# Two-layer hybrid network forward pass with streamed, split float32 weights

A Trainium2 kernel in Tile, and a series of changes to it. Each change is traced through the code, then its result is given.

`Weights` streams weight units in the fixed order of `stream_order`: at most four "raw" tiles are loaded by DMA, and `advance` splits each "s" unit into a high and a low half, kept in one "hl" tile. `min` gives each split to the least recently used entry of `self.rot`, plus the entries of a phase's own pool `hlx{n}` for units below `self.limit`. TensorE forms each product with a split unit as three matmuls into PSUM banks, drawn from the tags "acc" (4), "b" (2) and "c" (2). ScalarE and VectorE normalise, gate and update the residual `self.X`, and `run` goes through mixing and expert lookup for both layers, then feed-forward, recurrent and attention stages. Tile orders conflicting accesses by the order of the code, and a closed pool's memory passes on once its tiles are no longer accessed.

## The inputs

The reference program's inputs, by name, type and shape:

~~~text
x: float32 [1, 256, 1024]
c: float32 [1, 1024]
positions: int32 [1, 256]
norm1_g: float32 [2, 1024]
norm2_g: float32 [2, 1024]
w_ada: float32 [2, 1024, 6144]
b_ada: float32 [2, 6144]
w_in: float32 [2, 1024, 1792]
q_norm_g: float32 [2, 64]
k_norm_g: float32 [2, 64]
attn_sink: float32 [2, 8]
conv_w: float32 [2, 3, 256]
pool_w: float32 [2, 4, 64, 64]
pool_scale: float32 [2, 256]
w_out: float32 [2, 1024, 1024]
peer_wq: float32 [2, 1024, 2048]
peer_keys: float32 [2, 2, 128, 128]
peer_u: float32 [2, 16384, 1024]
peer_v: float32 [2, 16384, 1024]
ffn1_pre_g_2: float32 [2, 1024]
ffn1_w_gate_2: float32 [2, 1024, 2816]
ffn1_w_up_2: float32 [2, 1024, 2816]
ffn1_w_down_2: float32 [2, 2816, 1024]
ffn1_post_g_2: float32 [2, 1024]
mix_pre_g_2: float32 [2, 1024]
mix_post_g_2: float32 [2, 1024]
ffn2_pre_g_2: float32 [2, 1024]
ffn2_w_gate_2: float32 [2, 1024, 2816]
ffn2_w_up_2: float32 [2, 1024, 2816]
ffn2_w_down_2: float32 [2, 2816, 1024]
ffn2_post_g_2: float32 [2, 1024]
rg_w_in_2: float32 [1, 1024, 2688]
rg_conv_w_2: float32 [1, 4, 1344]
rg_conv_b_2: float32 [1, 1344]
rg_w_a_2: float32 [1, 16, 84, 84]
rg_b_a_2: float32 [1, 1344]
rg_w_x_2: float32 [1, 16, 84, 84]
rg_b_x_2: float32 [1, 1344]
rg_lambda_2: float32 [1, 1344]
rg_w_out_2: float32 [1, 1344, 1024]
kv_norm_g_2: float32 [1024]
w_kv_2: float32 [1024, 2048]
w_fgate_2: float32 [1024, 16]
b_fgate_2: float32 [16]
attn_w_q_2: float32 [1, 1024, 1024]
attn_w_o_2: float32 [1, 1024, 1024]
~~~

## The kernel

This version passes the check below. Parts that the changes do not touch are left out, as marked.

~~~python
from contextlib import ExitStack, contextmanager
import numpy as np
import concourse.bass as bass
import concourse.tile as tile
from concourse import mybir
F32 = mybir.dt.float32
F32R = mybir.dt.float32r
BF = mybir.dt.bfloat16
U32 = mybir.dt.uint32
I32 = mybir.dt.int32
AF = mybir.ActivationFunctionType
OP = mybir.AluOpType
AX = mybir.AxisListType
TCKW = dict(schedule_with_timeline_sim=False)
EPS = 1e-6
HL_MIX, SP_MIX, HL_B2, SP_B2, PRI = 3, 1, 3, 1, 150
HX_KV, HX_FF, HX_RG, HX_FA = 4, 5, 0, 3
NEG = -1e30
FF = 22
RB = 11
def _cols(v):
    v = np.asarray(v)
    return np.ascontiguousarray(v.reshape(-1, 128).T)
def _nblk(w):
    k, n = w.shape
    return w.reshape(k // 128, 128, n // 128, 128).transpose(2, 1, 0, 3).reshape(n // 128, 128, k)
def _pad_to(a, axis, n):
    w = [(0, 0)] * a.ndim
    w[axis] = (0, n - a.shape[axis])
    return np.pad(a, w)
def _blockdiag(w, n):
    nb, c, _ = w.shape
    out = np.zeros((n, n), w.dtype)
    for i in range(nb):
        out[i * c:(i + 1) * c, i * c:(i + 1) * c] = w[i]
    return out
def _band(n):
    lo = (128 * n) // 84 * 84
    hi = min(1344, -(-min(128 * n + 128, 1344) // 84) * 84)
    return list(range(lo // 128, (hi - 1) // 128 + 1))
BAND = [_band(n) for n in range(RB)]
BAND_POS = {}
# ... lines 43 to 45 left out
NBAND = len(BAND_POS)
VEC_SPEC = []
# ... lines 48 to 51 left out
VEC_SPEC += [("rgconv", 44), ("rgcb", 11), ("rgba", 11), ("rgbx", 11), ("rglam", 11), ("kvg", 8), ("bf", 1),
             ("cond", 8), ("inv", 1), ("eps", 1), ("eps4", 1)]
VOFF = {}
_o = 0
# ... lines 56 to 58 left out
NVEC = _o
CST_SPEC = [("ident", 128), ("ones", 128), ("iota", 128), ("rot", 128), ("bones", 128), ("blk2", 2),
            ("mask1", 512), ("causal", 256), ("rcnt", 512), ("sel", 16 * 128)]
COFF = {}
# ... lines 63 to 66 left out
NCST = _o
def _consts():
    c = np.zeros((128, NCST), np.float32)
    def put(name, a):
        o, w = COFF[name]
        c[:a.shape[0], o:o + w] = a
    put("ident", np.eye(128, dtype=np.float32))
    put("ones", np.ones((128, 128), np.float32))
    put("iota", np.tile(np.arange(128, dtype=np.float32), (128, 1)))
# ... lines 76 to 104 left out
def _layout(inp):
# ... lines 106 to 113 left out
    for l in range(2):
# ... lines 115 to 117 left out
        v[f"qg_{l}"] = np.tile(a["q_norm_g"][l], 2)[:, None]
        v[f"kg_{l}"] = np.tile(a["k_norm_g"][l], 2)[:, None]
        v[f"sink_{l}"] = np.tile(np.repeat(a["attn_sink"][l][hperm], 2)[None, :], (128, 1))
# ... lines 121 to 171 left out
def _interleave(main, side, after=0):
    out, s = [], 0
    n = len(main) - after
    for i, m in enumerate(main):
        out.append(m)
        want = 0 if i < after else (i - after + 1) * len(side) // n
        out += side[s:want]
        s = max(s, want)
    return out
def ada_part(l, part):
    return [("r", f"ada{l}", part * 8 + i) for i in range(8)]
def seq(name, n0, n1):
    return [("s", name, i) for i in range(n0, n1)]
def ffn_units(f, l):
    o = []
    for n in range(FF + 1):
        if n < FF:
            o += [("s", f"fg{f}{l}", n), ("s", f"fu{f}{l}", n)]
        if n > 1:
            o.append(("s", f"fd{f}{l}", n - 2))
    o.append(("s", f"fd{f}{l}", FF - 1))
    return o
def stream_order():
    o = ada_part(0, 1) + ada_part(0, 0)
    for l in range(2):
        rest = ada_part(l, 2) + ada_part(l, 4) + ada_part(l, 3)
        main = seq(f"win{l}", 0, 14) + seq(f"wout{l}", 4, 8) + seq(f"wout{l}", 0, 4)
        o += _interleave(main, rest, 4)
        o += seq(f"wq{l}", 0, 16) + seq(f"u{l}", 0, 128)
        o += seq(f"v{l}", 0, 66)
        side = ada_part(l, 5)
        if l == 0:
            side += ada_part(1, 1) + ada_part(1, 0)
        o += _interleave(seq(f"v{l}", 66, 128), side)
    o += ffn_units(1, 0)
    o += seq("rgin", 0, 22) + seq("rgout", 0, 11)
    o += ffn_units(2, 0)
    o += seq("wkvk", 0, 8) + seq("wkvv", 0, 8)
    o += ffn_units(1, 1)
    o += seq("awq", 0, 8) + seq("awo", 0, 8)
    o += ffn_units(2, 1)
    return o
class Weights:
    def __init__(self, nc, A, rawp, hlp, order):
        self.nc, self.A, self.rawp = nc, A, rawp
        self.base = self.rot = [[hlp, -1] for _ in range(3)]
        self.order = order
        self.pos = self.loaded = self.split = self.live = 0
        self.held = False
        self.ld, self.sp = 4, 2
        self.raw, self.hl = {}, {}
        self.hook = None
        self.extra, self.limit = [], 0
        self.pool_every = 0
    def load(self):
        while self.loaded < len(self.order) and self.live < self.ld:
            k, name, u = self.order[self.loaded]
            r = self.rawp.tile([128, 1024], F32, name="raw", tag="raw")
            self.nc.sync.dma_start(r, self.A[name][u])
            self.raw[self.loaded] = r
            self.loaded += 1
            self.live += 1
    def advance(self, upto):
        upto = min(upto, len(self.order) - 1)
        self.load()
        while self.split <= upto and self.split < self.loaded:
            i = self.split
            if self.order[i][0] == "s":
                r = self.raw.pop(i)
                rot = self.rot + self.extra if i < self.limit else self.rot
                e = min(rot, key=lambda e: e[1])
                e[1] = i
                t = e[0].tile([128, 2, 1024], F32R, name="hl", tag="hl")
                self.nc.scalar.copy(t[:, 0], r)
                e = self.nc.gpsimd if self.pool_every and i % self.pool_every == 0 else self.nc.vector
                e.tensor_tensor(t[:, 1], r, t[:, 0].bitcast(F32), op=OP.subtract)
                self.hl[i] = t
                self.live -= 1
                self.load()
            self.split += 1
    def get(self, name, u=None):
        if not name.startswith("ada"):
            self.hook()
        i = self.pos
        o = self.order[i]
        assert o[1] == name and (u is None or o[2] == u), (o, name, u)
        if self.held:
            self.held = False
            self.live -= 1
        self.advance(i + self.sp)
        self.pos += 1
        if o[0] == "r":
            self.held = True
            return self.raw.pop(i)
        return self.hl.pop(i)
    @contextmanager
    def phase(self, tc, prefixes, bufs):
        n = self.pos
        if prefixes[0] == "win" and n == 0:
            n = 16
        while n < len(self.order) and self.order[n][1].startswith(prefixes):
            n += 1
        with tc.tile_pool(name=f"hlx{n}", bufs=max(bufs, 1)) as p:
            self.extra, self.limit = [[p, self.split] for _ in range(bufs)], n
            yield
            self.extra, self.limit = [], 0
    def next_is(self, prefix):
        return self.pos < len(self.order) and self.order[self.pos][1].startswith(prefix)
class Kern:
    def __init__(self, ctx, tc, A, stop_after=None, dbg=None):
# ... lines 282 to 284 left out
        E = ctx.enter_context
        P = self.P = E(tc.tile_pool(name="pers", bufs=1))
        rawp = E(tc.tile_pool(name="raw", bufs=4))
        hlp = E(tc.tile_pool(name="hl", bufs=3))
        self.Hp = E(tc.tile_pool(name="H", bufs=2))
        self.ps = {k: E(tc.tile_pool(name="ps" + k, bufs=n, space=bass.MemoryType.PSUM))
                   for k, n in (("acc", 4), ("b", 2), ("c", 2))}
        self.ws = Weights(nc, A, rawp, hlp, stream_order())
        self.ws.hook = self.ada_side
        self.adap = None
        self.dum = P.tile([128, 1], F32, name="dum")
        self.adas = P.tile([128, 128], F32, name="adas")
        self.vecs = P.tile([128, NVEC], F32, name="vecs")
        nc.sync.dma_start(self.vecs, A["vecs"])
        o = COFF["rot"][0]
        self.cst = P.tile([128, o], F32, name="cst")
        self.X = P.tile([128, 8, 256], F32, name="X")
        self.mod = P.tile([128, 2, 48], F32, name="mod")
        self.cact = P.tile([128, 8], F32, name="cact")
        self.ck = P.tile([128, RB], F32, name="ck")
        self.cos = P.tile([128, 256], F32, name="cos")
        self.sin = P.tile([128, 256], F32, name="sin")
# ... lines 307 to 312 left out
        self.iotab = P.tile([128, 128], BF, name="iotab")
        nc.vector.tensor_copy(self.iotab, self.iota)
    def vec(self, name, i=None, n=1):
        o, w = VOFF[name]
        if i is None:
            return self.vecs[:, o:o + w]
        return self.vecs[:, o + i:o + i + n]
    def c(self, name):
        o, w = COFF[name]
        return self.cst[:, o:o + w]
    def cload(self, pool, name, shape=None, parts=128):
        o, w = COFF[name]
        t = pool.tile([parts, w], F32, name="c_" + name)
        self.nc.sync.dma_start(t, self.A["cst"][:parts, o:o + w])
        return t
    def bank(self, tag="b"):
        return self.ps[tag].tile([128, 512], F32, name="p" + tag, tag=tag)
    def bank2(self, tag="b"):
        return self.ps[tag].tile([128, 2, 256], F32, name="p" + tag, tag=tag)
    def mm3(self, out, w, c0, xh, xl, start, stop):
        mm = self.nc.tensor.matmul
        hi = w[:, 0, c0:c0 + 128]
        lo = w[:, 1, c0:c0 + 128]
        mm(out, hi, xh, start=start, stop=False, skip_group_check=True)
        mm(out, hi, xl, start=False, stop=False, skip_group_check=True)
        mm(out, lo, xh, start=False, stop=stop, skip_group_check=True)
    def pair(self, n0, n1, H, outb, kouter, kb=8):
        us = []
        if kouter:
            us = [self.ws.get(*n0), self.ws.get(*n1)]
            for k in range(kb):
                for i in range(2):
                    self.mm3(outb[:, i], us[i], k * 128, H[0][:, k], H[1][:, k], k == 0 and i == 0, k == kb - 1)
        else:
            for i, n in enumerate((n0, n1)):
                u = self.ws.get(*n)
                for k in range(kb):
                    self.mm3(outb[:, i], u, k * 128, H[0][:, k], H[1][:, k], k == 0, k == kb - 1)
    def group(self, names, H, outs, kb=8):
        us = [self.ws.get(*n) for n in names]
        for k in range(kb):
            for i, u in enumerate(us):
                self.mm3(outs[i // 2][:, i % 2], u, k * 128, H[0][:, k], H[1][:, k], k == 0 and i % 2 == 0,
                         k == kb - 1)
    def warm(self, func, after):
        self.nc.scalar.activation(self.dum, after, func, scale=0.0, bias=self.vec("eps"))
    def single(self, n, H, out, start=True, kb=8):
        u = self.ws.get(*n)
        for k in range(kb):
            self.mm3(out, u, k * 128, H[0][:, k], H[1][:, k], start and k == 0, k == kb - 1)
    def kstep(self, n, xh, xl, acc, first, last):
        u = self.ws.get(*n)
        for b in range(8):
            self.mm3(acc[b // 2][:, b % 2], u, b * 128, xh, xl, first and b % 2 == 0, last)
    def rstd_of(self, pool, terms, scale, eps, name="rstd"):
        nc = self.nc
        b = self.bank("c")
        for i, t in enumerate(terms):
            nc.tensor.matmul(b[:, :256], self.ones, t, start=(i == 0), stop=(i == len(terms) - 1))
        sd = pool.tile([128, 256], F32, name="sd", bufs=2)
        nc.scalar.activation(sd, b[:, :256], AF.Sqrt, scale=scale, bias=self.vec(eps))
        r = pool.tile([128, 256], F32, name=name, bufs=2)
        nc.vector.reciprocal(r, sd)
        return r
    def rstd_fast(self, pool, pieces, scale, eps):
        nc = self.nc
        sq = pool.tile([128, 8, 256], F32, name="sq")
        for i in range(4):
            nc.scalar.activation(sq[:, 2 * i:2 * i + 2], pieces[i], AF.Square)
        tt = nc.vector.tensor_tensor
        tt(sq[:, 0:2], sq[:, 0:2], sq[:, 2:4], op=OP.add)
        tt(sq[:, 0:2], sq[:, 0:2], sq[:, 4:6], op=OP.add)
        tt(sq[:, 0], sq[:, 0], sq[:, 1], op=OP.add)
        return self.rstd_of(pool, [sq[:, b] for b in (6, 7, 0)], scale, eps)
    def sumsq_x(self, pool):
        nc = self.nc
        sq = pool.tile([128, 8, 256], F32, name="sq")
        for i in range(2):
            nc.scalar.activation(sq[:, 4 * i:4 * i + 4], self.X[:, 4 * i:4 * i + 4], AF.Square)
        tt = nc.vector.tensor_tensor
        tt(sq[:, 0:4], sq[:, 0:4], sq[:, 4:8], op=OP.add)
        tt(sq[:, 0:2], sq[:, 0:2], sq[:, 2:4], op=OP.add)
        tt(sq[:, 0], sq[:, 0], sq[:, 1], op=OP.add)
        return sq[:, 0]
    def rstd_x(self, pool):
        with self.tc.high_priority(offset=PRI):
            return self.rstd_of(pool, [self.sumsq_x(pool)], 1.0 / 1024, "eps")
    def newH(self):
        return [self.Hp.tile([128, 8, 256], F32R, name="H", tag="H") for _ in range(2)]
    def split(self, H, k, src):
        self.nc.scalar.copy(H[0][:, k], src)
        self.nc.vector.tensor_tensor(H[1][:, k], src, H[0][:, k].bitcast(F32), op=OP.subtract)
    def stat_x(self, pool):
        return self.rstd_fast(pool, [self.X[:, 2 * i:2 * i + 2] for i in range(4)], 1.0 / 1024, "eps")
    def adaln(self, pool, l, which, r=None):
        with self.tc.high_priority(offset=PRI):
            return self.adaln_(pool, l, which, r)
    def adaln_(self, pool, l, which, r):
        nc = self.nc
        sh, sc = (0, 1) if which == 1 else (3, 4)
        g1 = pool.tile([128, 8], F32, name="g1")
# ... lines 414 to 417 left out
        H = self.newH()
        for b in range(0, 8, 2):
            xr = pool.tile([128, 2, 256], F32, name="xr", bufs=2)
            nc.vector.tensor_tensor(xr, self.X[:, b:b + 2], r[:, None, :].to_broadcast([128, 2, 256]), op=OP.mult)
            for i in range(2):
                nc.vector.tensor_scalar(xr[:, i], xr[:, i], g1[:, b + i:b + i + 1],
                                        self.mod[:, l, sh * 8 + b + i:sh * 8 + b + i + 1], op0=OP.mult, op1=OP.add)
                self.split(H, b + i, xr[:, i])
        return H
    def gain_block(self, H, gname, k):
        nc = self.nc
        g = self.vec(gname, k)
        nc.scalar.activation(H[0][:, k], self.X[:, k], AF.Copy, scale=g)
        nc.vector.scalar_tensor_tensor(H[1][:, k], self.X[:, k], g, H[0][:, k].bitcast(F32),
                                       op0=OP.mult, op1=OP.subtract)
    def gained(self, gname):
        H = self.newH()
        for k in range(8):
            self.gain_block(H, gname, k)
        return H
    def post(self, pool, acc, gname, half, nxt):
        with self.tc.high_priority(offset=PRI):
            return self.post_(pool, acc, gname, half, nxt)
    def post_(self, pool, acc, gname, half, nxt):
        nc = self.nc
        tt = nc.vector.tensor_tensor
        r = self.rstd_fast(pool, acc, (4.0 if half else 1.0) / 1024, "eps4" if half else "eps")
        rb = r[:, None, :].to_broadcast([128, 2, 256])
        yg = pool.tile([128, 4, 256], F32, name="yg")
        for b in range(4, 8):
            nc.scalar.activation(yg[:, b - 4], acc[b // 2][:, b % 2], AF.Copy, scale=self.vec(gname, b))
        H = self.newH() if nxt else None
        for i in range(4):
            s = slice(2 * i, 2 * i + 2)
            if i < 2:
                y = pool.tile([128, 2, 256], F32, name="yr", bufs=2)
# ... lines 454 to 464 left out
        return H
    def ada(self, l, part, pool):
        nc = self.nc
        bs = [self.bank("c") for _ in range(2)]
# ... lines 469 to 485 left out
    def ada_diag(self, l, part, c, b):
        for i in range(4):
            n = part * 8 + c * 4 + i
            self.nc.vector.scalar_tensor_tensor(self.adas, b[:, i * 128:(i + 1) * 128], 1.0, self.ident,
                                                op0=OP.mult, op1=OP.mult, accum_out=self.mod[:, l, n:n + 1])
    def ada_bias(self, l, part):
        m = self.mod[:, l, part * 8:part * 8 + 8]
        self.nc.vector.tensor_tensor(m, m, self.vec(f"bada_{l}", part * 8, 8), op=OP.add)
# ... lines 494 to 507 left out
    def ada_flush(self):
        if self.adap is None:
            return
        nc = self.nc
        l, part, a, _ = self.adap
        self.adap = None
        for c in range(2):
            b = self.bank("c")
            nc.tensor.matmul(b, self.ones, a[:, c * 512:(c + 1) * 512], start=True, stop=True)
            self.ada_diag(l, part, c, b)
        self.ada_bias(l, part)
    def ada_side(self):
        while self.ws.next_is("ada"):
            self.ada_unit()
        if self.adap is not None and self.ws.pos >= self.adap[3] + 3:
            self.ada_flush()
    def tables(self, pool):
        nc = self.nc
        pi = pool.tile([128, 256], I32, name="posi")
        nc.sync.dma_start(pi, self.A["pos"][0:1].to_broadcast([128, 256]))
        w = [pool.tile([128, 256], F32, name=f"tb{i}") for i in range(4)]
# ... lines 529 to 544 left out
    def log1p(self, pool, w, shape, nm):
        nc = self.nc
        ts, tt = nc.vector.tensor_scalar, nc.vector.tensor_tensor
        s = pool.tile(shape, F32, name=nm + "s")
        z = pool.tile(shape, F32, name=nm + "z")
        q = pool.tile(shape, F32, name=nm + "q")
# ... lines 551 to 560 left out
    def rg_consts(self, pool):
        nc = self.nc
        lam = self.vec("rglam")
        ab = pool.tile([128, RB], F32, name="rga")
        nc.vector.scalar_tensor_tensor(ab, lam, -1.0, lam, op0=OP.mult, op1=OP.max)
        nc.scalar.activation(ab, ab, AF.Exp, scale=-1.0)
        q = self.log1p(pool, ab, [128, RB], "rgl")
        nc.vector.tensor_scalar(ab, lam, -1.0, 0.0, op0=OP.mult, op1=OP.max)
        nc.vector.tensor_tensor(q, q, ab, op=OP.add)
        nc.vector.tensor_scalar(self.ck, q, 8.0, None, op0=OP.mult)
    def mixing(self, l):
        nc, tc, ws = self.nc, self.tc, self.ws
        mm, tt, ts = nc.tensor.matmul, nc.vector.tensor_tensor, nc.vector.tensor_scalar
        stt, act = nc.vector.scalar_tensor_tensor, nc.scalar.activation
        with tc.tile_pool(name=f"mix{l}", bufs=1) as pool, ws.phase(tc, ("win", "wout", "ada"), HL_MIX):
            ws.sp = SP_MIX
            rot = self.cload(pool, "rot")
            bones = self.cload(pool, "bones")
            blk2 = self.cload(pool, "blk2")
            mask = self.cload(pool, "mask1")
            rcnt = self.cload(pool, "rcnt")
            poolw = pool.tile([128, 2, 128], F32, name="poolw")
            nc.sync.dma_start(poolw, self.A[f"poolw{l}"])
            self.ada_alloc = lambda: pool.tile([128, 1024], F32, name="adaa", bufs=2)
            r = None
            if l == 0:
                r = self.stat_x(pool)
                self.ada(0, 1, pool)
                self.ada(0, 0, pool)
            H = self.adaln(pool, l, 1, r)
            if l == 0:
                self.tables(pool)
                self.rg_consts(pool)
            qb = [self.bank2("acc"), self.bank2("acc")]
            kvb = self.bank2("acc")
            self.group([(f"win{l}", i) for i in range(4)], H, qb)
            self.single((f"win{l}", 4), H, kvb[:, 0])
            self.single((f"win{l}", 5), H, kvb[:, 1], False)
            qg = pool.tile([128, 4, 256], F32, name="qg")
            sq = pool.tile([128, 5, 256], F32, name="sqq")
            kg = pool.tile([128, 256], F32, name="kg")
            vv = pool.tile([128, 2, 128], F32, name="vv")
            P_ = pool.tile([128, 16, 256], F32, name="P")
            AH = [pool.tile([128, 8, 256], F32R, name=f"AH{i}") for i in range(2)]
            def attention():
# ... lines 606 to 610 left out
                vt = pool.tile([128, 256], F32, name="vt")
                nc.scalar.copy(vt, kvb[:, 1])
                yield
                vtb = self.bank("c")
                for t in range(2):
                    nc.tensor.transpose(vtb[:, t * 128:t * 128 + 128], vt[:, t * 128:(t + 1) * 128], self.ident)
                nc.scalar.copy(vv, vtb[:, :256].rearrange("p (t d) -> p t d", t=2))
                sb = self.bank("c")
                for t in range(2):
                    for b in range(4):
                        mm(sb[:, 256 + t * 8 + 2 * b:256 + t * 8 + 2 * b + 2], sq[:, b, t * 128:(t + 1) * 128], blk2,
                           start=True, stop=True)
                mm(sb[:, :256], bones, sq[:, 4], start=True, stop=True)
                rq = pool.tile([128, 16], F32, name="rq")
                rk = pool.tile([128, 256], F32, name="rk")
                act(rq, sb[:, 256:272], AF.Sqrt, scale=1.0 / 64, bias=self.vec("eps"))
                act(rk, sb[:, :256], AF.Sqrt, scale=1.0 / 64, bias=self.vec("eps"))
                nc.vector.reciprocal(rq, rq)
                ts(rq, rq, 0.125, None, op0=OP.mult)
# ... lines 630 to 637 left out
                t2 = pool.tile([128, 5, 256], F32, name="rt2")
# ... lines 639 to 648 left out
                mx = pool.tile([128, 16], F32, name="mx")
                sm = pool.tile([128, 16], F32, name="sm")
# ... lines 651 to 669 left out
                es = pool.tile([128, 16], F32, name="es")
# ... lines 671 to 674 left out
                PT = [None] * 8
                for hd in range(8):
# ... lines 677 to 684 left out
                    PT[hd] = pool.tile([128, 2, 256], F32, name="PT", bufs=3)
# ... lines 686 to 700 left out
            cxs = pool.tile([128, 2, 256], F32, name="cxs")
# ... lines 702 to 705 left out
            cbs = pool.tile([128, 2, 256], F32, name="cbs")
# ... lines 707 to 709 left out
            up = pool.tile([128, 2, 258], F32, name="up")
            nc.gpsimd.memset(up, 0.0)
            tt(up[:, :, 1:257], ccb, cxs, op=OP.mult)
            yc = pool.tile([128, 2, 256], F32, name="yc")
# ... lines 714 to 724 left out
            pu = pool.tile([128, 2, 272], F32, name="pu")
            ps2 = pool.tile([128, 2, 272], F32, name="ps2")
            ps4 = pool.tile([128, 2, 272], F32, name="ps4")
# ... lines 728 to 738 left out
            pm = pool.tile([128, 2, 256], F32, name="pm")
# ... lines 740 to 765 left out
    def peer(self, l):
# ... lines 767 to 772 left out
        with es:
            pool = es.enter_context(tc.tile_pool(name=f"peer{l}", bufs=1))
            iT = [pool.tile([128, 256], BF, name=f"iT{i}") for i in range(2)]
            gT = pool.tile([128, 3, 256], BF, name="gT")
            gs = [None, None]
            gs[0] = pool.tile([128, 64, 256], F32, name="gs0")
            sub = tc.tile_pool(name=f"topk{l}", bufs=1)
            sp = sub.__enter__()
            H = self.adaln(sp, l, 2)
            keys = sp.tile([128, 2, 128], F32, name="keys")
            nc.sync.dma_start(keys, self.A[f"keys{l}"])
            I12 = [sp.tile([128, 2, 128], F32, name=f"I{i}") for i in range(2)]
            PV = sp.tile([128, 2, 8, 16], F32, name="PV")
            io16 = self.iota[:, None, :16].to_broadcast([128, 32, 16])
            def score(h, qs):
                sb = self.bank("b")
                for t in range(2):
                    for hf in range(2):
                        mm(sb[:, t * 256 + hf * 128:t * 256 + hf * 128 + 128], qs[:, hf, t * 128:(t + 1) * 128],
                           keys[:, hf], start=True, stop=True)
                S = sp.tile([128, 4, 128], F32, name="S", bufs=9)
                nc.scalar.copy(S.rearrange("p a b -> p (a b)"), sb)
                return S
            def topk(h, S):
                v = sp.tile([128, 2, 2, 16], F32, name="tv", bufs=2)
                ix = sp.tile([128, 2, 2, 16], U32, name="tix", bufs=2)
                S2 = S
                C = sp.tile([128, 2, 256], F32, name="tc", bufs=2)
                C2 = C
                pos = sp.tile([128, 2, 16], U32, name="tpos", bufs=2)
# ... lines 803 to 815 left out
                ixf = sp.tile([128, 2, 2, 16], F32, name="tixf", bufs=2)
# ... lines 817 to 835 left out
                ab = sp.tile([128, 2, 2, 16], U32, name="tab", bufs=2)
                abf = sp.tile([128, 2, 2, 16], F32, name="tabf", bufs=2)
# ... lines 838 to 841 left out
                oh = [sp.tile([128, 32, 16], F32, name=f"oh{q}", bufs=2) for q in range(2)]
# ... lines 843 to 855 left out
            def gates():
                pf = PV.rearrange("p t h k -> p (t h) k")
                E = sp.tile([128, 16, 16], F32, name="gE")
                sm = sp.tile([128, 16], F32, name="gsm")
# ... lines 860 to 866 left out
                for q, src in enumerate((I12[0], I12[1], Ef)):
# ... lines 868 to 873 left out
                    g = sp.tile([128, 256], F32, name="gres")
# ... lines 875 to 880 left out
            def select():
                for h in range(8):
                    while h not in Ss:
                        yield
                    yield from topk(h, Ss[h])
                yield from gates()
# ... lines 887 to 889 left out
            for h in range(8):
# ... lines 891 to 894 left out
                qs = sp.tile([128, 2, 256], F32, name="qs", bufs=2)
# ... lines 896 to 902 left out
                def fin(p):
                    j, b = p
                    act(gs[half][:, j:j + 2], b, AF.Gelu)
# ... lines 906 to 917 left out
            def gpart(half):
                pend1 = pend2 = None
                io = self.iotab[:, half * 64:half * 64 + 64]
                def build(s):
                    t4 = slice(4 * s, 4 * s + 4)
                    o1 = pool.tile([128, 4, 128], BF, name="o1", bufs=2)
                    o2 = pool.tile([128, 4, 64], BF, name="o2", bufs=1)
                    o3 = pool.tile([128, 3, 4, 64], BF, name="o3", bufs=2)
                    tt(o2, io[:, None, :].to_broadcast([128, 4, 64]),
                       iT[1][:, t4, None].to_broadcast([128, 4, 64]), op=OP.is_equal)
                    tt(o1, self.iotab[:, None, :].to_broadcast([128, 4, 128]),
                       iT[0][:, t4, None].to_broadcast([128, 4, 128]), op=OP.is_equal)
                    nc.gpsimd.tensor_tensor(o3, o2[:, None].to_broadcast([128, 3, 4, 64]),
                                            gT[:, :, t4, None].to_broadcast([128, 3, 4, 64]), op=OP.mult)
                    return o1, o3
# ... lines 933 to 956 left out
            p1 = es.enter_context(tc.tile_pool(name=f"gs1{l}", bufs=1))
            gs[1] = p1.tile([128, 64, 256], F32, name="gs1")
            upart(1, gpart(0), 1)
            acc = [self.bank2("acc") for i in range(4)]
            g1 = gpart(1)
            AHs = {}
            def asplit(j):
                if j % 4 == 0:
                    AHs[j // 4] = self.Hp.tile([128, 8, 256], F32R, name="AHl", tag="H")
                a = AHs[j // 4]
                i = j % 4
                src = gs[j // 64][:, j % 64]
                nc.scalar.copy(a[:, 2 * i], src)
                tt(a[:, 2 * i + 1], src, a[:, 2 * i].bitcast(F32), op=OP.subtract)
# ... lines 971 to 995 left out
    def ffn(self, pool, f, l, H, nxt):
# ... lines 997 to 1000 left out
        for n in range(FF + 1):
            if n < FF:
                if n == 0:
                    b2 = [self.bank2("b"), self.bank2("b")]
                    self.group([(f"f{c}{f}{l}", m) for m in range(2) for c in "gu"], H, b2)
                if n < 2:
                    b = b2[n]
                else:
                    b = self.bank2("b")
                    self.pair((f"fg{f}{l}", n), (f"fu{f}{l}", n), H, b, False)
                if n == 0:
                    r = self.rstd_x(pool)
                    rb = r[:, None, :].to_broadcast([128, 2, 256])
                g = pool.tile([128, 2, 256], F32, name="fgu", bufs=2)
                tt(g, b, rb, op=OP.mult)
                s = pool.tile([128, 256], F32, name="fs", bufs=2)
# ... lines 1017 to 1020 left out
                h = pool.tile([128, 2, 256], F32R, name="fh", bufs=3)
# ... lines 1022 to 1024 left out
            if n > 1:
                if acc is None:
                    acc = [self.bank2("acc") for i in range(4)]
                h = fh.pop(n - 2)
                self.kstep((f"fd{f}{l}", n - 2), h[:, 0], h[:, 1], acc, n == 2, False)
        h = fh.pop(FF - 1)
        self.kstep((f"fd{f}{l}", FF - 1), h[:, 0], h[:, 1], acc, False, True)
        return self.post(pool, acc, f"f{f}post_{l}", True, nxt)
    def rg(self, pool, l, H, nxt):
        nc, ws = self.nc, self.ws
        mm, tt, ts = nc.tensor.matmul, nc.vector.tensor_tensor, nc.vector.tensor_scalar
        stt, act = nc.vector.scalar_tensor_tensor, nc.scalar.activation
        y = pool.tile([128, RB, 256], F32, name="ry")
        R = pool.tile([128, RB, 256], F32, name="rR")
        Ii = pool.tile([128, RB, 256], F32, name="rI")
        Aa = pool.tile([128, RB, 256], F32, name="rA")
        T = pool.tile([128, RB, 256], F32, name="rT")
        G = pool.tile([128, RB, 256], F32, name="rG")
        def conv(n, src):
            p = pool.tile([128, 260], F32, name="rp", bufs=3)
            nc.gpsimd.memset(p[:, 0:4], 0.0)
            tt(p[:, 4:260], src, r, op=OP.mult)
            ts(y[:, n], p[:, 1:257], self.vec("rgconv", n), self.vec("rgcb", n), op0=OP.mult, op1=OP.add)
            for k in range(1, 4):
                stt(y[:, n], p[:, 1 + k:257 + k], self.vec("rgconv", k * RB + n), y[:, n], op0=OP.mult, op1=OP.add)
        def gates(n):
            b = self.bank2("c")
            ks = BAND[n]
            nk_, o = len(ks), BAND_POS[n, ks[0]]
            w = pool.tile([128, 3, 2, 128], F32, name="wax", bufs=3)
            nc.sync.dma_start(w[:, :nk_], self.A["rgw"][:, o * 256:(o + nk_) * 256].rearrange(
                "p (k q c) -> p k q c", k=nk_, q=2))
            for q in range(2):
                for i, k in enumerate(ks):
                    mm(b[:, q], w[:, i, q], y[:, k], start=(i == 0), stop=(i == nk_ - 1))
            act(R[:, n], b[:, 0], AF.Sigmoid, bias=self.vec("rgba", n))
            act(Ii[:, n], b[:, 1], AF.Sigmoid, bias=self.vec("rgbx", n))
# ... lines 1062 to 1087 left out
        nk = pool.tile([128, RB], F32, name="nk")
        nk2 = pool.tile([128, RB], F32, name="nk2")
# ... lines 1090 to 1092 left out
        for n in range(0, RB, 2):
            if n == 0:
                b2 = [self.bank2("b"), self.bank2("b")]
                self.group([("rgin", i) for i in range(4)], H, b2)
            b = b2[n // 2] if n < 4 else self.bank2("b")
            if n < 4:
                pass
            elif n + 1 < RB:
                self.pair(("rgin", n), ("rgin", n + 1), H, b, False)
            else:
                self.single(("rgin", n), H, b[:, 0])
            if n == 0:
                r = self.rstd_x(pool)
            for i in range(min(2, RB - n)):
                conv(n + i, b[:, i])
            if n >= 4:
# ... lines 1109 to 1111 left out
        for n in range(0, RB, 2):
            b = self.bank2("b")
            w = min(2, RB - n)
            if w == 2:
                self.pair(("rgin", RB + n), ("rgin", RB + n + 1), H, b, False)
            else:
                self.single(("rgin", RB + n), H, b[:, 0])
            tt(G[:, n:n + w], b[:, :w], rb[:, :w], op=OP.mult)
            for _ in range(3):
                next(side, None)
        acc = [self.bank2("acc") for i in range(4)]
        for _ in side:
            pass
# ... lines 1125 to 1128 left out
        def prep(n):
            h = pool.tile([128, 2, 256], F32R, name="rh", bufs=4)
            tt(G[:, n], G[:, n], y[:, n], op=OP.mult)
            nc.scalar.copy(h[:, 0], G[:, n])
            tt(h[:, 1], G[:, n], h[:, 0].bitcast(F32), op=OP.subtract)
            hs[n] = h
        prep(0)
        prep(1)
        for n in range(RB):
# ... lines 1138 to 1140 left out
            self.kstep(("rgout", n), h[:, 0], h[:, 1], acc, n == 0, n == RB - 1)
        return self.post(pool, acc, f"mpost_{l}", False, nxt)
    def kv(self, pool, ap, H):
        nc, ws = self.nc, self.ws
        mm, tt, ts = nc.tensor.matmul, nc.vector.tensor_tensor, nc.vector.tensor_scalar
        stt, act = nc.vector.scalar_tensor_tensor, nc.scalar.activation
        wf = pool.tile([128, 8, 16], F32, name="wf")
# ... lines 1148 to 1150 left out
        hg = pool.tile([128, 8, 256], F32, name="hg")
        for k in range(8):
            nc.gpsimd.tensor_scalar(hg[:, k], self.X[:, k], self.vec("kvg", k), None, op0=OP.mult)
        K = self.KT = ap.tile([128, 8, 256], F32, name="KT")
        V = self.V = ap.tile([128, 2, 1024], F32, name="V")
        rt = pool.tile([128, 2], F32, name="rt")
        for n in range(0, 8, 2):
            if n == 0:
                b2 = [self.bank2("b"), self.bank2("b")]
                self.group([("wkvk", i) for i in range(4)], H, b2)
            b = b2[n // 2] if n < 4 else self.bank2("b")
            if n >= 4:
                self.pair(("wkvk", n), ("wkvk", n + 1), H, b, False)
            if n == 0:
                r = self.rstd_x(pool)
                rb = r[:, None, :].to_broadcast([128, 2, 256])
            tt(K[:, n:n + 2], b, rb, op=OP.mult)
            if n == 0:
                tb = self.bank("c")
                for t in range(2):
                    nc.tensor.transpose(tb[:, t * 128:(t + 1) * 128], r[:, t * 128:(t + 1) * 128], self.ident)
                for t in range(2):
                    nc.vector.tensor_copy(rt[:, t:t + 1], tb[:, t * 128:t * 128 + 1])
        fb = self.bank("c")
        for k in range(8):
            mm(fb[:16, :256], wf[:, k], hg[:, k], start=(k == 0), stop=(k == 7))
        vb = [[self.bank("acc") for c in range(2)] for t in range(2)]
        z = pool.tile([16, 256], F32, name="fz")
        e = pool.tile([16, 256], F32, name="fe")
# ... lines 1180 to 1183 left out
        for k in range(8):
            u = ws.get("wkvv", k)
            for t in range(2):
                for a, b in ((0, 0), (0, 1), (1, 0)):
                    for c in range(2):
                        mm(vb[t][c], H[a][:, k, t * 128:(t + 1) * 128], u[:, b, c * 512:(c + 1) * 512],
                           start=(k == 0 and a == 0 and b == 0), stop=(k == 7 and a == 1), skip_group_check=True)
        q = self.log1p(pool, e, [16, 256], "fl")
        stt(z, z, 0.0, q, op0=OP.min, op1=OP.subtract)
        on = pool.tile([16, 256], F32, name="fon")
        nc.gpsimd.memset(on, 1.0)
        cT = pool.tile([16, 256], F32, name="fcT")
        nc.vector.tensor_tensor_scan(out=cT, data0=on, data1=z, initial=0.0, op0=OP.mult, op1=OP.add)
        self.negc = ap.tile([16, 256], F32, name="negc")
        ts(self.negc, cT, -1.0, None, op0=OP.mult)
        self.cq = ap.tile([128, 2, 16], F32, name="cq")
        tb = self.bank("c")
        for t in range(2):
            nc.tensor.transpose(tb[:, t * 16:t * 16 + 16], cT[:, t * 128:(t + 1) * 128], self.ident[:16, :16])
# ... lines 1203 to 1206 left out
    def fattn(self, pool, l, H, nxt):
        nc, ws = self.nc, self.ws
        mm, tt, ts = nc.tensor.matmul, nc.vector.tensor_tensor, nc.vector.tensor_scalar
        stt, act = nc.vector.scalar_tensor_tensor, nc.scalar.activation
        r8 = pool.tile([128, 256], F32, name="r8")
        Q = pool.tile([128, 8, 256], F32, name="Q")
        AH = [pool.tile([128, 8, 256], F32R, name=f"fAH{i}") for i in range(2)]
        mx = pool.tile([128, 32], F32, name="fmx")
        sm = pool.tile([128, 32], F32, name="fsm")
        st = {}
        def s1(h):
# ... lines 1218 to 1224 left out
            L = pool.tile([128, 384], F32, name="fL", bufs=4)
# ... lines 1226 to 1237 left out
        def s2(h):
            L = st[h]
# ... lines 1240 to 1242 left out
            ts(L[:, 256:], L[:, 256:], sm[:, 2 * h + 1:2 * h + 2], None, op0=OP.mult)
            b = self.bank("c")
            tr = nc.tensor.transpose
            tr(b[:, 0:128], L[:, 256:384], self.ident)
            tr(b[:, 128:256], L[:, 0:128], self.ident)
            tr(b[:, 256:384], L[:, 128:256], self.ident)
            PT = pool.tile([128, 384], F32, name="fPT", bufs=4)
# ... lines 1250 to 1252 left out
        def s3(h):
            PT = st.pop(h)
            if h % 2 == 0:
                ob[0] = self.bank("c")
            o = ob[0][(h % 2) * 64:(h % 2) * 64 + 64]
            mm(o[:, :256], self.V[:, 0, h * 64:h * 64 + 64], PT[:, 0:256], start=True, stop=False)
            mm(o[:, 128:256], self.V[:, 1, h * 64:h * 64 + 64], PT[:, 256:384], start=False, stop=True)
            if h % 2 == 1:
                self.split(AH, h // 2, ob[0][:, :256])
        def heads():
            for i in range(16 + 4):
                if i < 16:
                    s1(i)
                if 2 <= i < 18:
                    s2(i - 2)
                if 4 <= i:
                    s3(i - 4)
                yield
        side = heads()
        for n in range(0, 8, 2):
            if n == 0:
                b2 = [self.bank2("acc"), self.bank2("acc")]
                self.group([("awq", i) for i in range(4)], H, b2)
            b = b2[n // 2] if n < 4 else self.bank2("acc")
            if n >= 4:
                self.pair(("awq", n), ("awq", n + 1), H, b, False)
            if n == 0:
                r = self.rstd_x(pool)
                ts(r8, r, 0.125, None, op0=OP.mult)
                rb = r8[:, None, :].to_broadcast([128, 2, 256])
            tt(Q[:, n:n + 2], b, rb, op=OP.mult)
# ... lines 1284 to 1286 left out
        for _ in side:
            pass
        acc = [self.bank2("acc") for i in range(4)]
        for k in range(8):
            self.kstep(("awo", k), AH[0][:, k], AH[1][:, k], acc, k == 0, k == 7)
        return self.post(pool, acc, f"mpost_{l}", False, nxt)
    def out(self):
        self.nc.sync.dma_start(self.A["out"], self.X)
    def run(self):
        tc = self.tc
        def stage(name):
            if self.dbg is not None and name in self.dbg:
                self.nc.sync.dma_start(self.dbg[name], self.X)
            return self.stop_after == name
        for l in range(2):
            self.mixing(l)
            if stage(f"mix{l}"):
                return self.out()
            self.peer(l)
            if stage(f"peer{l}"):
                return self.out()
        H = self.gained("f1pre_0")
        hx = self.ctx.enter_context(tc.tile_pool(name="hlb", bufs=HL_B2))
        self.ws.rot = self.ws.base + [[hx, -1] for _ in range(HL_B2)]
        self.ws.sp = SP_B2
        for l in range(2):
            with tc.tile_pool(name=f"b2{l}", bufs=1) as ap:
                if l == 1:
                    with tc.tile_pool(name="kv", bufs=1) as pool, self.ws.phase(tc, ("wkv",), HX_KV):
                        self.kv(pool, ap, H)
                        H = self.gained("f1pre_1")
                with tc.tile_pool(name=f"f1{l}", bufs=1) as pool, self.ws.phase(tc, ("fg", "fu", "fd"), HX_FF):
                    H = self.ffn(pool, 1, l, H, f"mpre_{l}")
                if stage(f"f1{l}"):
                    return self.out()
                with tc.tile_pool(name=f"m{l}", bufs=1) as pool, \
                        self.ws.phase(tc, ("rg", "aw"), HX_RG if l == 0 else HX_FA):
                    H = (self.rg if l == 0 else self.fattn)(pool, l, H, f"f2pre_{l}")
                if stage(f"m{l}"):
                    return self.out()
                with tc.tile_pool(name=f"f2{l}", bufs=1) as pool, self.ws.phase(tc, ("fg", "fu", "fd"), HX_FF):
                    H = self.ffn(pool, 2, l, H, "kvg" if l == 0 else None)
                if stage(f"f2{l}") and l == 0:
                    return self.out()
        self.out()
def kernel(**inputs):
# ... lines 1333 to 1336 left out
    A = {}
    feed = {}
    for k, v in arrays.items():
        feed[f"in_{k}"] = v
        A[k] = nc.dram_tensor(f"in_{k}", v.shape, mybir.dt.from_np(v.dtype), kind="ExternalInput").ap()
    A["out"] = nc.dram_tensor("out_0_dram", (128, 8, 256), F32, kind="ExternalOutput").ap()
# ... lines 1343 to 1348 left out
~~~

## The check

Each version is built for the chip and then run in the instruction-level simulator with its race detector on. The run must end, and the outputs must be finite and agree with the reference within bounds. A version can fail by a data race (a PSUM bank conflict among them), a semaphore race, a deadlock, NaN or inf, wrong values, a read of memory that it has not written, or a refusal by the build. The simulator fills memory that was never written with NaN and refuses most reads of bytes that still belong to an earlier tile. Tile gives a tile its slot at its first write; tiles of one tag take their slots in the order in which the code first writes them, while other ready work may be reordered; a deadlock over slots is found when the kernel is built.

## Change 1, to the kernel above

~~~diff
--- before.py
+++ after.py
@@ -394,9 +394,8 @@
         tt(sq[:, 0:2], sq[:, 0:2], sq[:, 2:4], op=OP.add)
         tt(sq[:, 0], sq[:, 0], sq[:, 1], op=OP.add)
         return sq[:, 0]
-    def rstd_x(self, pool):
-        with self.tc.high_priority(offset=PRI):
-            return self.rstd_of(pool, [self.sumsq_x(pool)], 1.0 / 1024, "eps")
+    def rstd_x(self, pool, s):
+        return self.rstd_of(pool, [s], 1.0 / 1024, "eps")
     def newH(self):
         return [self.Hp.tile([128, 8, 256], F32R, name="H", tag="H") for _ in range(2)]
     def split(self, H, k, src):
@@ -1009,7 +1008,7 @@
                     b = self.bank2("b")
                     self.pair((f"fg{f}{l}", n), (f"fu{f}{l}", n), H, b, False)
                 if n == 0:
-                    r = self.rstd_x(pool)
+                    r = self.rstd_x(pool, self.sumsq_x(pool))
                     rb = r[:, None, :].to_broadcast([128, 2, 256])
                 g = pool.tile([128, 2, 256], F32, name="fgu", bufs=2)
                 tt(g, b, rb, op=OP.mult)
@@ -1102,7 +1101,7 @@
             else:
                 self.single(("rgin", n), H, b[:, 0])
             if n == 0:
-                r = self.rstd_x(pool)
+                r = self.rstd_x(pool, self.sumsq_x(pool))
             for i in range(min(2, RB - n)):
                 conv(n + i, b[:, i])
             if n >= 4:
@@ -1162,7 +1161,7 @@
             if n >= 4:
                 self.pair(("wkvk", n), ("wkvk", n + 1), H, b, False)
             if n == 0:
-                r = self.rstd_x(pool)
+                r = self.rstd_x(pool, self.sumsq_x(pool))
                 rb = r[:, None, :].to_broadcast([128, 2, 256])
             tt(K[:, n:n + 2], b, rb, op=OP.mult)
             if n == 0:
@@ -1277,7 +1276,7 @@
             if n >= 4:
                 self.pair(("awq", n), ("awq", n + 1), H, b, False)
             if n == 0:
-                r = self.rstd_x(pool)
+                r = self.rstd_x(pool, self.sumsq_x(pool))
                 ts(r8, r, 0.125, None, op0=OP.mult)
                 rb = r8[:, None, :].to_broadcast([128, 2, 256])
             tt(Q[:, n:n + 2], b, rb, op=OP.mult)
~~~

The change takes `high_priority` off `rstd_x`, which now receives the sum of squares from a `sumsq_x` call made by each caller. Two things are to be checked: whether the "c" bank, `sq` and `rstd` tiles that produce `r` can get their slots while both `b2` banks wait for `r`, and whether `sumsq_x` reads `self.X` only after `post_` has finished updating it.

`rstd_of` takes one "c" bank, and `psc` has two slots apart from the two of `psb` and the four of `psacc`. In `ffn` the code first writes `b2` with 4 × 8 × 3 = 96 matmuls. Then come the squares into `sq`, the matmul with `self.ones`, `Sqrt` and `reciprocal`, and only then `tt(g, b, rb, op=OP.mult)`. No step that makes `r` reads `b2`. `sq` has one slot, taken next by `rstd_fast` at the stage's end; `sd` and `rstd` have two. The third "b" bank, at `n == 2`, waits for the product of `n == 0`, hence for `r`, and `r` waits for earlier code only. In `kv` the bank `tb` follows `r`, and in `fattn` the generator `heads` has not started. No circle forms.

`sumsq_x` reads `self.X` in two `Square` activations. The `post` that updates `self.X` has returned before the stage begins, so its writes stand earlier in the code, and Tile makes the later reads wait for them. Priority ranks ready instructions and removes no such dependency. The next update of `self.X` waits for these reads in the same way.

Verdict: it passes the check.

Result: the version passed the check.

## Change 2, to the kernel above

~~~diff
--- before.py
+++ after.py
@@ -572,7 +572,8 @@
         nc, tc, ws = self.nc, self.tc, self.ws
         mm, tt, ts = nc.tensor.matmul, nc.vector.tensor_tensor, nc.vector.tensor_scalar
         stt, act = nc.vector.scalar_tensor_tensor, nc.scalar.activation
-        with tc.tile_pool(name=f"mix{l}", bufs=1) as pool, ws.phase(tc, ("win", "wout", "ada"), HL_MIX):
+        with tc.tile_pool(name=f"mix{l}", bufs=1) as pool, tc.tile_pool(name=f"mixh{l}", bufs=HL_MIX) as hx:
+            ws.rot = ws.base + [[hx, -1] for _ in range(HL_MIX)]
             ws.sp = SP_MIX
             rot = self.cload(pool, "rot")
             bones = self.cload(pool, "bones")
~~~

The change replaces `ws.phase` in `mixing` by a pool `mixh{l}` of `HL_MIX` buffers, whose entries are added to `ws.rot`. Two things are to be checked: whether every "hl" tile taken from `mixh{l}`, lookahead units included, is last read before that pool closes, and whether `ws.rot` holds no entry of a closed pool when `advance` splits the weights that follow `mixing`.

Units 0 to 15 are "r" units, units 16 to 61 belong to `mixing`, 22 of them "s", and unit 62 is `wq0` 0. The six entries all start at -1, so `min` takes three of `hlp`, then three of `mixh0`, in turn. Unit 62 is "s" split number 22 counted from 0, and 22 mod 6 = 4 is a `mixh0` entry. It is split when `get` takes unit 61, an `ada0` unit gathered in `mixing`'s own `adaa` tile: `self.advance(i + self.sp)` reaches 62 with `SP_MIX` = 1. Its matmul stands in `peer`, after `mixh0` has closed.

What `ws.rot` holds afterwards places only later units; the circle needs none of them. The `wq0` matmul needs `H` from `self.adaln(sp, l, 2)`. `adaln_` writes `xr` in `topk0`, on memory given up by `mixing`'s pools, and `mixh0` gives up its bytes only after unit 62's matmul. So `H` and that matmul wait for each other.

The following units need `H` too. Three fill the slots of `hlp`, and the next `self.nc.scalar.copy(t[:, 0], r)` finds none. Four loaded units keep all "raw" slots, so the next load waits as well: a deadlock.

Verdict: it deadlocks.

Result: the version deadlocked.

~~~text
DeadlockException: Deadlock detected!
Tile hl_1495 (needed by I-1496, InstTensorCopy from kernel.py::245) is waiting for a slot of tag 'hl' (without tag= or offset=, a tile's tag is its name) of pool 'hl' (bufs=3); all of that tag's slots are held by hl_1429, hl_1434, hl_1439.
Tile raw_1498 (needed by I-1499, InstDMACopy from kernel.py::230) is waiting for a slot of tag 'raw' (without tag= or offset=, a tile's tag is its name) of pool 'raw' (bufs=4); all of that tag's slots are held by raw_1427, raw_1432, raw_1437, raw_1442.
If the tiles on a line above must be live at the same time, raise bufs= for their tag or give some of them another tag.
  line 1344, in kernel: with tile.TileContext(nc, **TCKW) as tc, ExitStack() as ctx:
~~~

## Change 3, to the kernel above

~~~diff
--- before.py
+++ after.py
@@ -267,12 +267,10 @@
     @contextmanager
     def phase(self, tc, prefixes, bufs):
         n = self.pos
-        if prefixes[0] == "win" and n == 0:
-            n = 16
         while n < len(self.order) and self.order[n][1].startswith(prefixes):
             n += 1
         with tc.tile_pool(name=f"hlx{n}", bufs=max(bufs, 1)) as p:
-            self.extra, self.limit = [[p, self.split] for _ in range(bufs)], n
+            self.extra, self.limit = [[p, -1] for _ in range(bufs)], n
             yield
             self.extra, self.limit = [], 0
     def next_is(self, prefix):
@@ -287,8 +285,7 @@
         rawp = E(tc.tile_pool(name="raw", bufs=4))
         hlp = E(tc.tile_pool(name="hl", bufs=3))
         self.Hp = E(tc.tile_pool(name="H", bufs=2))
-        self.ps = {k: E(tc.tile_pool(name="ps" + k, bufs=n, space=bass.MemoryType.PSUM))
-                   for k, n in (("acc", 4), ("b", 2), ("c", 2))}
+        self.ps = E(tc.tile_pool(name="ps", bufs=8, space=bass.MemoryType.PSUM))
         self.ws = Weights(nc, A, rawp, hlp, stream_order())
         self.ws.hook = self.ada_side
         self.adap = None
@@ -325,10 +322,10 @@
         t = pool.tile([parts, w], F32, name="c_" + name)
         self.nc.sync.dma_start(t, self.A["cst"][:parts, o:o + w])
         return t
-    def bank(self, tag="b"):
-        return self.ps[tag].tile([128, 512], F32, name="p" + tag, tag=tag)
-    def bank2(self, tag="b"):
-        return self.ps[tag].tile([128, 2, 256], F32, name="p" + tag, tag=tag)
+    def bank(self, name="pb"):
+        return self.ps.tile([128, 512], F32, name=name, tag="b")
+    def bank2(self, name="pb"):
+        return self.ps.tile([128, 2, 256], F32, name=name, tag="b")
     def mm3(self, out, w, c0, xh, xl, start, stop):
         mm = self.nc.tensor.matmul
         hi = w[:, 0, c0:c0 + 128]
@@ -366,7 +363,7 @@
             self.mm3(acc[b // 2][:, b % 2], u, b * 128, xh, xl, first and b % 2 == 0, last)
     def rstd_of(self, pool, terms, scale, eps, name="rstd"):
         nc = self.nc
-        b = self.bank("c")
+        b = self.bank("pst")
         for i, t in enumerate(terms):
             nc.tensor.matmul(b[:, :256], self.ones, t, start=(i == 0), stop=(i == len(terms) - 1))
         sd = pool.tile([128, 256], F32, name="sd", bufs=2)
~~~

The change starts the extra entries of `phase` at -1, drops its special start at unit 16, and merges three PSUM pools into one eight-slot tag. Two things are to be checked: whether every bank can get a slot in code order while the four `acc` banks are held, and whether the first "hl" tiles in `hlx{n}` can get memory without waiting on work queued behind their own copies.

Each PSUM tile is 512 F32 per partition, one 2 KiB bank, and the Trainium skill's page "PSUM — Partial Sum Buffer" gives eight banks for the eight slots. The strings at the call sites now only name tiles. In `ffn` the four `acc` banks are first written at `n == 2`. Each pass adds one bank from `pair`, emptied by `tt(g, b, rb, op=OP.mult)`, and `post` adds one "pst" bank: five. In `kv` the four `vb` banks stand beside `fb` and `tb`: six. `rg` and `fattn` run `for _ in side:` to its end before `kstep` writes `acc`. In `mixing` and `peer` too, the banks live at one point of the code fit eight slots together. First writes keep code order, so no later bank displaces an earlier one.

Unit 0 is named `ada0`, which matches "ada", so without the special start the limit of the first phase is still 62. Entries at -1 send early units of a phase to `hlx{n}`, whose memory comes from pools already closed. Every access to those pools is written before the phase and reads no unit split inside it. The copies therefore wait for earlier work only, and a group of four units finds four distinct entries among at least six.

Verdict: it passes the check.

Result: the version passed the check.

## Change 4, on top of change 1

~~~diff
--- before.py
+++ after.py
@@ -11,7 +11,7 @@
 AF = mybir.ActivationFunctionType
 OP = mybir.AluOpType
 AX = mybir.AxisListType
-TCKW = dict(schedule_with_timeline_sim=False)
+TCKW = dict(schedule_with_timeline_sim=True)
 EPS = 1e-6
 HL_MIX, SP_MIX, HL_B2, SP_B2, PRI = 3, 1, 3, 1, 150
 HX_KV, HX_FF, HX_RG, HX_FA = 4, 5, 0, 3
@@ -272,7 +272,7 @@
         while n < len(self.order) and self.order[n][1].startswith(prefixes):
             n += 1
         with tc.tile_pool(name=f"hlx{n}", bufs=max(bufs, 1)) as p:
-            self.extra, self.limit = [[p, self.split] for _ in range(bufs)], n
+            self.extra, self.limit = [[p, -1] for _ in range(bufs)], n
             yield
             self.extra, self.limit = [], 0
     def next_is(self, prefix):
~~~

The change turns `schedule_with_timeline_sim` on and starts the extra entries of `phase` at -1 instead of `self.split`. Two things are to be checked: whether the timeline order lets each "hl", "raw" and PSUM tile get its slot without a cycle of waits, and whether the units that `min` now sends first to `hlx{n}` can get memory that earlier pools have released.

The flag reorders ready work; first writes within a tag keep code order. `load` runs while `self.live < self.ld`, which is 4, and `self.live` falls after an "s" unit's copy and subtract, or at the next `get` for an "r" unit, so a further "raw" write waits only for reads that the code has before it. A matmul needs at most the four units of a `group`. With the extras at -1, `min` always takes the least recently used of at least six entries there, so the four have distinct slots. A unit split ahead can wait, but no matmul of an earlier unit reads it. For `r`, the "c" bank comes from `psc`, while `b2` holds other tags, and `sq`, `sd` and `rstd` are SBUF tiles written from `self.X` and that bank. Each wait points to earlier code, in any order of ready work.

A phase opens `hlx{n}` after the previous stage's pools have closed. All accesses to their tiles are written earlier and use only units taken earlier. `self.limit` keeps units of the next stage out of `hlx{n}`, so no closed pool holds a tile with a later reader. Its memory becomes free without help from the new copies.

Verdict: it passes the check.

Result: the version passed the check.

## Change 5, on top of change 4

~~~diff
--- before.py
+++ after.py
@@ -11,7 +11,7 @@
 AF = mybir.ActivationFunctionType
 OP = mybir.AluOpType
 AX = mybir.AxisListType
-TCKW = dict(schedule_with_timeline_sim=True)
+TCKW = dict(schedule_with_timeline_sim=False)
 EPS = 1e-6
 HL_MIX, SP_MIX, HL_B2, SP_B2, PRI = 3, 1, 3, 1, 150
 HX_KV, HX_FF, HX_RG, HX_FA = 4, 5, 0, 3
~~~

The change turns `schedule_with_timeline_sim` off again, while the extra entries of `phase` still start at -1 and `rstd_x` still runs without `high_priority`. Two things are to be checked: whether the first "hl" tiles in `hlx{n}` can get memory without waiting on work queued behind their own copies, and whether the tiles that produce `r` can get slots while both `b2` banks are held.

Take the second `ffn` of `l == 0`. While `rg` ran, `HX_RG` = 0 left `self.extra` empty, so the unit split ahead at the last `rgout` went to `self.rot`. Then `m0` closes and the phase opens `hlx{n}` with five entries at -1, which `min` takes first. The bytes they reuse may belong to tiles such as `G` and `y`, last accessed by `prep` and the code ahead of `post`'s return. Those accesses need only `rgin` and `rgout` units, all split already. The `scalar.copy` into `hlx{n}` waits for them, and none of them reads its result, so whichever ready work runs first, the wait ends.

For `r`, `b2` holds two "b" banks in `ffn`, `rg` and `kv`, and two "acc" banks in `fattn`. `rstd_of` writes a "c" bank, a tag with two slots of its own, and reads `sq` and `self.ones`. `sq` has one slot, and within the stage its only other taker, `rstd_fast` in `post_`, comes after the last `kstep`. `sd` and `rstd` have two each. Nothing between `sumsq_x` and `reciprocal` reads `b2`, so `r` is made and the banks are then read and freed.

Verdict: it passes the check.

Result: the version passed the check.

## Change 6, to the kernel above

~~~diff
--- before.py
+++ after.py
@@ -272,7 +272,7 @@
         while n < len(self.order) and self.order[n][1].startswith(prefixes):
             n += 1
         with tc.tile_pool(name=f"hlx{n}", bufs=max(bufs, 1)) as p:
-            self.extra, self.limit = [[p, self.split] for _ in range(bufs)], n
+            self.extra, self.limit = [[p, -1] for _ in range(bufs)], n
             yield
             self.extra, self.limit = [], 0
     def next_is(self, prefix):
~~~

The change starts the extra entries of `phase` at -1 instead of `self.split`, so `min` ranks them differently against the entries of `self.rot`. Two things are to be checked: whether the first "hl" tiles in `hlx{n}` can get memory without waiting on work queued behind their own copies, and whether each unit split into `hlx{n}` is last read before that pool closes.

In the first phase the three `hlp` entries also stand at -1 and come first in the list, so units 16, 17 and 18 go to `hlp` and the next "s" unit to `hlx{n}`. In `mixing` of layer 1 the `hlp` entries carry recent indices, so the first three splits inside the phase go to `hlx{n}`. That memory comes from the pools of `peer` for layer 0, closed by then. Each access to them is written before the phase and reads only units taken earlier, so none depends on the new copies. The four units of `group` plus one ahead, `SP_MIX` = 1, are five live tiles on six least-recently-used entries.

A unit enters `hlx{n}` only if `i < self.limit`. The limit counts names with the phase's prefixes: 62 for the first `mixing`, whose last "s" unit is 59, while unit 62, `wq0`, goes to `self.rot`. `ffn` takes all 22 × 3 = 66 units of its phase before it returns, and `kv` and `fattn` take 16 each. `get` asserts the order. Every reader of `hlx{n}` thus stands inside the `with`.

Verdict: it passes the check.

Result: the version passed the check.
